# A change to a kernel

A Trainium2 kernel in Tile. Each change is traced through the code before it is run; then its result is given, and at the end why.

## The inputs

From the reference program:

~~~python
D_MODEL = 1024
BATCH = 1
SEQ = 1024
DEPTH = 2
N_CONV_LAYERS = DEPTH // 2
N_ATTN_LAYERS = DEPTH - N_CONV_LAYERS
N_HEADS = 8
HEAD_DIM = D_MODEL // (2 * N_HEADS)
V_HEAD_DIM = 2 * HEAD_DIM
CONV_WIDTH = 31
FFN_CONV_WIDTH = 3
D_FF = ((8 * D_MODEL // 3 + 255) // 256) * 256
N_BUCKETS = 32
MAX_DISTANCE = 128
MAX_EXACT = N_BUCKETS // 2
Q_BLOCK = 128
EPS = 1e-6
kernel_name = "yoco_conformer_diffattn_hybrid"
_drawn_inputs = setup_inputs
def setup_inputs(seed: int = 0) -> dict:
    key = jax.random.key(seed)
    ks = jax.random.split(key, 25)
    f32 = jnp.float32
    def nrm(k, shape, s):
        return jax.random.normal(k, shape, f32) * s
    D, F, H, A, Bn = D_MODEL, D_FF, N_HEADS, N_CONV_LAYERS, N_ATTN_LAYERS
    return {
        "x": nrm(ks[0], (BATCH, SEQ, D), 1.0),
        "c": nrm(ks[1], (BATCH, D), 1.0),
        "mod_w": nrm(ks[2], (DEPTH, D, 6 * D), D ** -0.5),
        "mod_b": nrm(ks[3], (DEPTH, 6 * D), 0.02),
        "norm_g": 1.0 + nrm(ks[4], (DEPTH, 4, D), 0.05),
        "cm_w1": nrm(ks[5], (A, D, 2 * D), D ** -0.5),
        "cm_b1": nrm(ks[6], (A, 2 * D), 0.02),
        "cm_dw": nrm(ks[7], (A, CONV_WIDTH, D), CONV_WIDTH ** -0.5),
        "cm_dwb": nrm(ks[8], (A, D), 0.02),
        "cm_ln_g": 1.0 + nrm(ks[9], (A, D), 0.05),
        "cm_ln_b": nrm(ks[10], (A, D), 0.02),
        "cm_w2": nrm(ks[11], (A, D, D), D ** -0.5),
        "cm_b2": nrm(ks[12], (A, D), 0.02),
        "kv_norm_g": 1.0 + nrm(ks[13], (D,), 0.05),
        "w_k": nrm(ks[14], (D, H * 2 * HEAD_DIM), D ** -0.5),
        "w_v": nrm(ks[15], (D, H * V_HEAD_DIM), D ** -0.5),
        "w_q": nrm(ks[16], (Bn, D, H * 2 * HEAD_DIM), D ** -0.5),
        "lam": nrm(ks[17], (Bn, 4, HEAD_DIM), 0.1),
        "subln_g": 1.0 + nrm(ks[18], (Bn, V_HEAD_DIM), 0.05),
        "w_o": nrm(ks[19], (Bn, H * V_HEAD_DIM, D), (H * V_HEAD_DIM) ** -0.5),
        "rel_bias": nrm(ks[20], (N_BUCKETS, H), 0.5),
        "ffn_w_in": nrm(ks[21], (DEPTH, D, 2 * F), D ** -0.5),
        "ffn_dw": nrm(ks[22], (DEPTH, FFN_CONV_WIDTH, 2 * F), FFN_CONV_WIDTH ** -0.5),
        "ffn_dwb": nrm(ks[23], (DEPTH, 2 * F), 0.02),
        "ffn_w_out": nrm(ks[24], (DEPTH, F, D), F ** -0.5),
    }
def setup_inputs(seed=0):
    import zlib
    import numpy as np
    out = dict(_drawn_inputs(seed))
    spreads = {}
    factors = {'cm_b1': 4.677, 'cm_ln_b': 3.483, 'lam': 3.822, 'ffn_dwb': 3.51}
    for name, (base, spread) in spreads.items():
        noise = np.random.default_rng([zlib.crc32(name.encode()), seed]).standard_normal(out[name].shape)
        drawn = base * np.exp(spread * noise) if base else spread * noise
        out[name] = __import__('jax').numpy.asarray(drawn.astype(out[name].dtype))
    for name, factor in factors.items():
        out[name] = (out[name] * factor).astype(out[name].dtype)
    return out
~~~

## The kernel

This version passes the check below. Parts that the changes do not touch are left out, as marked.

~~~python
import itertools
import math
from contextlib import ExitStack
import numpy as np
import concourse.bass as bass
import concourse.tile as tile
from concourse import mybir
from concourse.masks import make_identity
from concourse._compat import with_exitstack
F32 = mybir.dt.float32
F32R = mybir.dt.float32r
I32 = mybir.dt.int32
# ... lines 13 to 15 left out
P = 128
S = 1024
D = 1024
KC = D // P
NT = 4
HALF = 512
NH = 8
HD = 64
F = 2816
FC = F // P
CW = 31
HIST = CW - 1
EPS = 1e-6
LINIT = 0.8 - 0.6 * math.exp(-0.3)
NEG = -1e30
NRAW = 3
NW = 2
NS2 = 3
NHT = 8
NDG = 2
NXT = 2
NTAP = 3
NSG = 1
TA, TB = 7, 0
P1, P2, P3, P4 = 1, 1, 0.7, 1
BPOS = [6]
BMID = 4
GPOS = 2
XB = 0
SQA, SQB = 0, 8
NCB, CBE = 44, 60
MB = 10
AE, BE = 52, 52
FBN, WOP = 54, 6
ZB0 = 2
GW = 384
PARTS = [(0, 8), (8, 16), (16, 22)]
PARTS_LAST = [(0, 6), (6, 12), (12, 18), (18, 22)]
COLS = {}
NCOL0 = 2 * 6 * 8 + 2 * 4 * 8
_n = 0
for _name, _w in [("modb", 2 * 6 * 8), ("normg", 2 * 4 * 8), ("kvg", 8), ("b1", 16), ("dw", CW * 8),
                  ("dwb", 8), ("lng", 8), ("lnb", 8), ("fdw", 2 * 3 * 44), ("fdwb", 2 * 44), ("subg", 1)]:
# ... lines 59 to 65 stand in the diff
QS = 10
TOK = (1, 6, 2, 5, 3, 7, 4)
BANK = {1: 0, 2: 0, 6: 1, 5: 2, 3: 2, 7: 3, 4: 3}
OPEN = (1, 6, 5, 7)
BSRC = {1: (0, 0), 2: (0, 1), 3: (1, 1)}
TSRC = {5: (0, 0), 4: (0, 1), 7: (1, 0), 6: (1, 1)}
ASRC = {1: 0, 7: 1, 2: 2, 4: 3, 5: 4, 6: 5, 3: 6}
def interleave(main, *others):
    state = [[g, n, a, b, 0] for g, n, a, b in others]
    step = 0
    for _ in main:
        step += 1
        for st in state:
            g, n, a, b, done = st
            want = n if step >= b else int(n * max(0, step - a) / (b - a))
            while st[4] < want:
                if next(g, "end") == "end":
                    st[4] = 10 ** 9
                else:
                    st[4] += 1
    for st in state:
        for _ in st[0]:
            pass
def drain(g):
    for _ in g:
        pass
@with_exitstack
def trunk(ctx: ExitStack, tc: tile.TileContext, x, mw, cols, grow, w1, w2, wk, wv, wq, wo, win, wout, relb, onehot, lamr, out):
    nc = tc.nc
    V, A, G, T = nc.vector, nc.scalar, nc.gpsimd, nc.tensor
    dma = nc.sync.dma_start
    PSUM = bass.MemoryType.PSUM
    cst = ctx.enter_context(tc.tile_pool(name="cst", bufs=1))
    dr = ctx.enter_context(tc.tile_pool(name="dr", bufs=1, space=bass.MemoryType.DRAM))
    hT = ctx.enter_context(tc.tile_pool(name="hT", bufs=NHT))
    front = ExitStack()
    fc = front.enter_context(tc.tile_pool(name="fc", bufs=1))
    wp = front.enter_context(tc.tile_pool(name="wp", bufs=NW))
    big = front.enter_context(tc.tile_pool(name="big", bufs=1))
    pu = front.enter_context(tc.tile_pool(name="pu", bufs=2, space=PSUM))
    py = front.enter_context(tc.tile_pool(name="py", bufs=4, space=PSUM))
    pm = front.enter_context(tc.tile_pool(name="pm", bufs=2, space=PSUM))
    uid = [0]
    def nm(s):
        uid[0] += 1
        return f"{s}_{uid[0]}"
# ... lines 112 to 118 left out
        return pool.tile([P, 512], F32, tag=tag, name=nm(name or "P" + tag))
# ... lines 120 to 122 left out
    G.memset(ones, 1.0)
    crow = fc.tile([P, D], F32, name="crow")
    dma(out=crow, in_=grow[1].broadcast_to([P, D]))
    sv0 = cst.tile([P, NCOL0], F32, name="sv0")
    dma(out=sv0, in_=cols[:, 0:NCOL0])
# ... lines 128 to 149 left out
    def wsplit(src, mk=None):
        raw = wp.tile([P, 1024], F32, tag="raw", bufs=NRAW, name=nm("raw"))
        dma(out=raw, in_=src)
        plan["debt"] += plan["pool"]
        e = V
        if plan["debt"] >= 1.0:
            plan["debt"] -= 1.0
            e = G
        if mk is not None:
# ... lines 159 to 172 left out
    def hpair():
        return hT.tile([P, 512], F32R, tag="h", name=nm("hT")), hT.tile([P, 512], F32R, tag="l", name=nm("hT"))
# ... lines 175 to 185 left out
    def tokmm(act, wsrc, nh, evac, rows_in_turn=False, post=None):
# ... lines 187 to 196 left out
        if rows_in_turn:
            ws = [wsplit(wsrc(nh, pr)) for pr in range(n // 2)]
            for t in range(NT):
# ... lines 200 to 202 left out
                if post is not None:
# ... lines 204 to 206 left out
        for pr in range(n // 2):
            w = wsplit(wsrc(nh, pr))
            for f in (2 * pr, 2 * pr + 1):
# ... lines 210 to 214 left out
        if post is not None:
# ... lines 216 to 222 left out
    ALL = slice(0, D)
    def halfcols(nh):
        return slice(nh * 512, (nh + 1) * 512)
# ... lines 226 to 231 left out
    def transposing(xn, res, *outs, keep=None):
        for k in range(KC):
            ps = pbank(pm, "m")
            for t in range(NT):
                T.transpose(ps[:, t * P:(t + 1) * P], xn[t][:, k * P:(k + 1) * P], ident)
            for r, (mk, scale, shift) in zip(res, outs):
                hf = s2('hf')
                if shift is None:
                    A.activation(hf, ps, AF.Copy, scale=scale[:, k:k + 1])
                else:
                    A.activation(hf, ps, AF.Identity, bias=shift[:, k:k + 1], scale=scale[:, k:k + 1])
                if keep is not None:
                    dma(out=keep[k // 2][:, (k % 2) * 512:(k % 2 + 1) * 512], in_=hf)
                hi, lo = mk()
                V.tensor_copy(hi, hf)
                V.tensor_tensor(out=lo, in0=hf, in1=hi.bitcast(F32), op=ALU.subtract)
                r.append((hi, lo))
            yield
    def transposed(xn, mk, scale, shift):
        res = []
        drain(transposing(xn, [res], (mk, scale, shift)))
# ... lines 253 to 264 left out
    def load_late(y, src):
        xt = s4()
        G.tensor_copy(xt[0:1, 0:1], y[0:1, 0:1])
        dma(out=xt, in_=src)
# ... lines 269 to 288 left out
        dma(out=raw, in_=mw[l, v, k])
# ... lines 290 to 301 left out
    def mod_scale(l, v, g, r):
        yield from mod_col(l, v, r)
        mod_gain(l, g, r)
    def gate_row(l, v, g, r, gdr=None):
        m = sm(8)
        yield from mod_col(l, v, m)
        V.tensor_tensor(out=m, in0=m, in1=col("normg", (l * 4 + g) * 8, 8), op=ALU.mult)
        if gdr is None:
            gdr = dr.tile([1, D], F32, name=nm("gdr"))
        dma(out=gdr[0].rearrange("(k p) -> p k", p=P), in_=m)
        if r is not None:
# ... lines 313 to 317 left out
    def chain(*gs):
        for g in gs:
            yield from g
    xd = [[dr.tile([P, D], F32, name=f"xd{i}_{t}") for t in range(2 * NT)] for i in range(3)]
    def ffn(l, half, hT, y, gn, ss2, parts=PARTS, last=None):
        def wsrc(part):
            return lambda nh, pr: wout[l, nh, (part[0] // 2) + pr]
        for ip, part in enumerate(parts):
# ... lines 326 to 352 left out
            for nh in range(2):
                def evac(t, nh, ps):
                    sl = slice(nh * 512, (nh + 1) * 512)
# ... lines 356 to 359 left out
                def post(t, nh):
                    gated(y, t, nh, gn, ss2, G if last and nh == 1 else None)
# ... lines 362 to 364 left out
                yield from tokmm(gts, wsrc(part), nh, evac, last is not None and nh == 1 and end, post if end else None)
# ... lines 366 to 374 left out
    def glu(cv, half, c, psa, psg):
# ... lines 376 to 378 left out
        if half == 0:
            G.memset(u[:, 0:HIST], 0.0)
# ... lines 381 to 386 left out
    def conv(cv, c, u, res, csum, ntap, pool, tag):
# ... lines 388 to 402 left out
        if c == 1:
            G.tensor_tensor(out=csum, in0=res[0], in1=acc, op=ALU.add)
        elif c > 1:
            G.tensor_tensor(out=csum, in0=csum, in1=acc, op=ALU.add)
        yield
    def lnorm_stats(cs_, csum, npool, out):
# ... lines 409 to 411 left out
        for k in range(KC):
            V.scalar_tensor_tensor(out=cs_[k], in0=psm, scalar=-1.0 / D, in1=cs_[k], op0=ALU.mult, op1=ALU.add)
            if k < npool:
                sq = csum if k == 0 else s2()
                A.activation(sq, cs_[k], AF.Square)
                if k > 0:
                    G.tensor_tensor(out=csum, in0=csum, in1=sq, op=ALU.add)
# ... lines 419 to 431 left out
    def lnorm_silu(cs_, y, mk, res, pool=()):
        for k in range(KC):
            (G if k in pool else V).tensor_tensor(out=cs_[k], in0=cs_[k], in1=y, op=ALU.mult)
# ... lines 435 to 441 left out
    s_m0, sh_m0, s_f0, sh_f0, s_m1, sh_m1, s_f1, sh_f1 = [c8(f"mod{n}") for n in range(8)]
# ... lines 443 to 457 left out
    cv_open = ExitStack()
    cv = cv_open.enter_context(tc.tile_pool(name="cv", bufs=1))
# ... lines 460 to 472 left out
    trA = transposing(load_x(0), [hTs[0]], (hpair, s_m0, sh_m0))
# ... lines 474 to 497 left out
    for c in range(KC):
# ... lines 499 to 503 left out
        if mm is not None:
            nxt.append(glu(cv, 0, c + 2, *mm))
        drain(g)
        if c == XB:
            drain(transposing(load_x(1), [hTs[1]], (gpair, s_m0, sh_m0)))
# ... lines 509 to 512 left out
    dma(out=b2, in_=grow[0].broadcast_to([P, D]))
    def w2_half(half, zs, between=(), also=iter(())):
# ... lines 515 to 520 left out
        for nh in range(2):
            for _ in tokmm(zs, lambda nh, pr: w2[nh, pr], nh, evac, post=post):
# ... lines 523 to 531 left out
    drain(lnorm_silu(cA, rA[0], hpair, zA, (2, 5, 7)))
# ... lines 533 to 536 left out
    hA = transposed(xn, hpair, s_f0, sh_f0)
    cB, rB = [], []
    sumB = cv.tile([P, 512], F32, tag='csum', name='sumB')
    def conv_b():
        for c in range(KC):
            yield from conv(cv, c, us[c], cB, sumB, TB, pm, "m")
        yield from lnorm_stats(cB, sumB, SQB, rB)
    yA, ssA = ytiles("yf"), sm(8)
    f = ffn(0, 0, hA, yA, gn_f0, ssA)
# ... lines 546 to 549 left out
    xnA = residual(yA, ssA, 0, lambda t: xd[0][t], lambda t: xd[1][t])
    qd = [[dr.tile([P, 2, 512], F32, name=f"qd{h}_{half}") for half in range(2)] for h in range(NH)]
    kd = [dr.tile([P, 2, S], F32, name=f"kd{h}") for h in range(NH)]
    vd = [dr.tile([NT, P, 2, D], F32, name=f"vd{half}") for half in range(2)]
    od = [[dr.tile([P, 512], F32, name=f"od{h}_{half}") for half in range(2)] for h in range(NH)]
    rbt = cst.tile([P, NH], F32, name="rbt")
    G.memset(rbt, 0.0)
    G.memset(rbt[32:64, :], NEG)
    dma(out=rbt[0:32, :], in_=relb)
    zcol = cst.tile([P, 1], F32, name="zcol")
    G.memset(zcol, 0.0)
    gd = []
    def strips():
        oh = s4()
        dma(out=oh[:, 0:GW], in_=onehot)
        for h in range(NH):
# ... lines 566 to 568 left out
            T.matmul(ps[:, 0:GW], lhsT=lh[:, 0:P], rhs=oh[:, 0:GW], start=True, stop=True)
            st = s2()
            V.tensor_copy(st[:, 0:GW], ps[:, 0:GW])
            V.tensor_scalar(st[:, 0:GW], st[:, 0:GW], st[:, 0:1], None, op0=ALU.subtract)
            g = dr.tile([P * GW], F32, name=f"gd{h}")
            dma(out=g.rearrange("(p w) -> p w", w=GW), in_=st[:, 0:GW])
            gd.append(g)
            yield
    def qkv(half, hq, hkv, also_q=iter(()), also_v=iter(())):
        def stored(ps, scale, dst):
            hl = big.tile([P, 1024], F32R, tag="yf", bufs=4, name=nm("hl"))
            hi, lo = hl[:, 0:512], hl[:, 512:1024]
            if scale is None:
                A.copy(hi, ps)
                V.tensor_tensor(out=lo, in0=ps, in1=hi.bitcast(F32), op=ALU.subtract)
            else:
                A.activation(hi, ps, AF.Copy, scale=scale)
                V.scalar_tensor_tensor(out=lo, in0=ps, scalar=scale, in1=hi.bitcast(F32), op0=ALU.mult, op1=ALU.subtract)
            dma(out=dst, in_=hl.bitcast(F32).rearrange("p (l t) -> p l t", l=2))
        for h in range(NH):
            next(also_q, None)
            ps = pbank(pu, "u")
            featmm(ps, [wsplit(wq[h])], hq)
            stored(ps, 0.125, qd[h][half])
        for h in range(NH):
            ps = pbank(pu, "u")
            featmm(ps, [wsplit(wk[h])], hkv)
            stored(ps, None, kd[h][:, :, half * 512:(half + 1) * 512])
        def evac(t, nh, ps):
            sl = slice(nh * 512, (nh + 1) * 512)
            stored(ps, None, vd[half][t][:, :, sl])
        for nh in range(2):
            for _ in tokmm(hkv, lambda nh, pr: wv[nh, pr], nh, evac):
                next(also_v, None)
        drain(also_v)
    def two_heads(xn):
        res = [], []
        return transposing(xn, res, (hpair, s_m1, sh_m1), (gpair, col("kvg", 0, 8), None)), *res
    trA, hqA, hkvA = two_heads(xnA)
    hB_in = w2_half(1, zB, also=trA)
    cv_open.close()
    plan['pool'] = P2
    hB = []
    qkv(0, hqA, hkvA, strips(), transposing(hB_in, [hB], (hpair, s_f0, sh_f0)))
    lmt = s4()
    dma(out=lmt[:, 0:256], in_=lamr.broadcast_to([P, 256]))
# ... lines 615 to 624 left out
    def attn(at, half, ssq):
        nkb_all = (half + 1) * NT
        pend = []
        for h in range(NH):
            K = at.tile([P, 2, 512], F32R, tag="K", name=nm("K"))
            Vh = [at.tile([P, NT, P], F32R, tag=f"V{hl}", name=nm("V")) for hl in range(2)]
            BT = at.tile([P, 256], F32, tag="BT", name=nm("BT"))
            for hl in range(2):
                dma(out=K.bitcast(F32)[hl * 64:(hl + 1) * 64], in_=kd[h][:, hl, 0:512].rearrange("(c d) t -> d c t", c=2))
                dma(out=Vh[hl].bitcast(F32), in_=vd[0][:, :, hl, h * P:(h + 1) * P].rearrange("k p e -> p k e"))
            skew = gd[h][P - 1:P - 1 + P * (GW - 1)].rearrange("(p w) -> p w", w=GW - 1)
            dma(out=BT, in_=skew[:, 0:256])
            for pr in range(2):
                at_a = []
                Q = at.tile([P, 2, 2, 256], F32R, tag="Q", name=nm("Q"))
                for hl in range(2):
                    for dup in range(2):
                        dma(out=Q.bitcast(F32)[dup * 64:(dup + 1) * 64, :, hl, :],
                            in_=qd[h][half][:, hl, pr * 256:(pr + 1) * 256].rearrange("(c d) t -> d c t", c=2))
                for tq in range(2):
                    if tq == 1 and pend:
                        pend.pop()()
                    tl = 2 * pr + tq
# ... lines 648 to 659 left out
                    for c in range(2):
# ... lines 661 to 663 left out
                        for a, b in segs:
                            ps = pbank(pm, "m", "Psc")
                            for hl in range(2):
                                T.matmul(ps[:, 0:b - a], lhsT=Q[:, c, hl, tq * P:(tq + 1) * P], rhs=K[:, c, a:b],
# ... lines 668 to 692 left out
                nkb = half * NT + 2 * pr + 2
                po = pbank(pm, "m", "Pav")
                for g0 in range(0, nkb, 4):
                    g1 = min(g0 + 4, nkb)
                    ah = at.tile([P, 4, 256], F32R, tag="ah", name=nm("ah"))
                    al = at.tile([P, 4, 256], F32R, tag="al", name=nm("al"))
                    for tq in range(2):
                        ge = min(g1, nkb - 1 + tq)
                        n = ge - g0
                        sl = slice(tq * P, (tq + 1) * P)
# ... lines 703 to 708 left out
                        if ge < g1:
                            G.memset(ah.bitcast(F32)[:, n:n + 1, sl], 0.0)
                            G.memset(al.bitcast(F32)[:, n:n + 1, sl], 0.0)
# ... lines 712 to 716 left out
                o = at.tile([P, 256], F32, tag='o', name=nm('o'))
                A.copy(o, po[:, 0:256])
                dma(out=od[h][half][:, pr * 256:(pr + 1) * 256], in_=o)
                sq = at.tile([P, 256], F32, tag='sq', name=nm('sq'))
                A.activation(sq, po[:, 0:256], AF.Square)
                def sums(h=h, pr=pr, sq=sq):
                    pq = pbank(pm, "m", "Psq")
                    for t in range(2):
                        T.matmul(pq[:, t:t + 1], lhsT=sq[:, t * P:(t + 1) * P], rhs=ones[:, 0:1], start=True, stop=True,
                                 skip_group_check=True)
                    i = h * NT + 2 * pr
                    V.tensor_copy(ssq[:, i:i + 2], pq[:, 0:2])
                pend.append(sums)
                yield
        for p in pend:
            p()
    NAT = NH * 6
    def wo_norm(ssq):
        V.tensor_scalar(ssq, ssq, 1.0 / (2 * HD), EPS, op0=ALU.mult, op1=ALU.add)
        return newton(ssq, sm(NH * NT), sm(NH * NT))
    def diagonals(dg, y):
        V.tensor_tensor(out=dg.rearrange("p (t q) -> p t q", q=P), in0=ident[:, None, :].broadcast_to([P, NT, P]),
                        in1=y[:, :, None].broadcast_to([P, NT, P]), op=ALU.mult)
    def wo_pre(half, yn, mk, act):
        for h in range(NH):
            if h % 2 == 0:
                o2 = big.tile([P, 1024], F32, tag="ym", bufs=4, name=nm("o2"))
                for i in range(2):
                    dma(out=o2[:, i * 512:(i + 1) * 512], in_=od[h + i][half])
            o = o2[:, (h % 2) * 512:(h % 2 + 1) * 512]
            dg = s2("dg")
            diagonals(dg, yn[:, h * NT:(h + 1) * NT])
            ps = pbank(pm, "m")
            T.matmul(ps, lhsT=ones, rhs=dg, start=True, stop=True)
            V.scalar_tensor_tensor(out=o, in0=o, scalar=subg, in1=ps, op0=ALU.mult, op1=ALU.mult)
            hi, lo = mk()
            split(hi, lo, o)
            act.append((hi, lo))
            yield
    def wo_half(half, act, gn, also=iter(())):
        y, ss2 = ytiles("ym"), sm(8)
        def evac(t, nh, ps):
            A.copy(y[t][:, halfcols(nh)], ps)
        def post(t, nh):
            gated(y, t, nh, gn, ss2)
        for nh in range(2):
            for _ in tokmm(act, lambda nh, pr: wo[nh, pr], nh, evac, post=post):
                if nh == 1:
                    next(also, None)
                    next(also, None)
        drain(also)
# ... lines 768 to 774 stand in the diff
    def blocks(t):
        return t.rearrange("p (k two j) -> p two k j", two=2, j=P)
    def sums_t(j, u, v, st):
        dma(out=u, in_=wout[1, 0, j])
        dma(out=v, in_=wout[1, 1, j])
        yield
        u0, u1, v0, v1 = u[:, 0:512], u[:, 512:1024], v[:, 0:512], v[:, 512:1024]
        for o, a, b in ((u0, v0, u0), (v0, v1, v0), (v1, v1, u0), (u1, u1, v1)):
            G.tensor_tensor(out=o, in0=a, in1=b, op=ALU.subtract)
            yield
        st(ftd[j][0], u)
        st(ftd[j][1], v)
    def sums_s(q, x, y, s, st):
        dma(out=y, in_=win[1, q + FC])
        yield
        (x0, x1), (y0, y1) = [[blocks(t)[:, i] for i in range(2)] for t in (x, y)]
        s_ = s.rearrange("p (k j) -> p k j", j=P)
        G.tensor_tensor(out=s_, in0=y0, in1=y1, op=ALU.add)
        yield
        G.tensor_tensor(out=y0, in0=x0, in1=y0, op=ALU.subtract)
        yield
        G.tensor_tensor(out=x0, in0=s_, in1=x0, op=ALU.subtract)
        yield
        G.tensor_tensor(out=x1, in0=x1, in1=x0, op=ALU.subtract)
        st(sxd[q], x)
        st(syd[q], y)
        st(s1d[q], s)
        yield
    def front_sums(js, qs):
        def p4():
            return pre_.tile([P, 1024], F32, tag="p4", bufs=NPRE, name=nm("p4"))
        held = []
        def st(out, in_):
            held.append((out, in_))
        def flush(n):
            while len(held) > n:
                o, i = held.pop(0)
                dma(out=o, in_=i)
        for j in js:
            g = sums_t(j, p4(), p4(), st)
            next(g)
            flush(0)
            yield
            yield from g
        for q in qs:
            x = p4()
            dma(out=x, in_=win[1, q])
            g = sums_s(q, x, p4(), pre_.tile([P, 512], F32, tag="p2", bufs=NPRE // 2, name=nm("p2")), st)
            next(g)
            flush(0)
# ... lines 825 to 831 stand in the diff
    gn_m1 = grow_tile()
    plan['pool'] = P3
    f = ffn(0, 1, hB, yB, gn_f0, ssB)
    interleave(itertools.islice(f, 60), (attn(at, 0, ssqA), NAT, 0, AE),
               (chain(gate_row(1, 2, 1, gn_m1, gd_m1), mod_scale(1, 4, 2, s_f1), mod_col(1, 3, sh_f1),
                       gate_row(1, 5, 3, None, gd_f1)), 32, 0, 60), (front_sums(range(FC // 2), range(QS, FC)), 5 * (FC // 2) + 6 * (FC - QS), 0, 60))
    ynA = wo_norm(ssqA)
    actA = []
    alongside(f, wo_pre(0, ynA, gpair, actA))
# ... lines 841 to 849 stand in the diff
    ab = att.enter_context(tc.tile_pool(name="ab", bufs=1, reuse_waits="tile"))
    psc = att.enter_context(tc.tile_pool(name="psc", bufs=2, space=PSUM, reuse_waits="tile"))
    ptr = att.enter_context(tc.tile_pool(name="ptr", bufs=1, space=PSUM, reuse_waits="tile"))
    pav = att.enter_context(tc.tile_pool(name="pav", bufs=1, space=PSUM, reuse_waits="tile"))
    pf = att.enter_context(tc.tile_pool(name="pf", bufs=1, space=PSUM, reuse_waits="tile"))
# ... lines 855 to 861 stand in the diff
    def wpair():
        return w2k("wh", F32R), w2k("wl", F32R)
    def opair():
        return [opool[0].tile([P, 512], F32R, tag="o", bufs=NHS, name=nm("op")) for _ in range(2)]
    def bsm(n):
        return back.tile([P, n], F32, tag=f"sm{n}", bufs=6, name=nm("sm"))
    def bank(name="P"):
        return bpool[0].tile([P, 512], F32, tag="b", bufs=8, name=nm(name))
    def bnewton(v, n):
        y, t = bsm(n), bsm(n)
        return newton(v, y, t)
    def brms(ss, n):
        V.tensor_scalar(ss, ss, 1.0 / D, EPS, op0=ALU.mult, op1=ALU.add)
        return bnewton(ss, n)
    bplan = {"pool": 0.0, "debt": 0.0}
    def eng():
        bplan["debt"] += bplan["pool"]
        if bplan["debt"] >= 1.0:
            bplan["debt"] -= 1.0
            return G
        return V
    def split_by(hi, lo, src, e):
        A.copy(hi, src)
        e.tensor_tensor(out=lo, in0=src, in1=hi.bitcast(F32), op=ALU.subtract)
    def loaded(src, mk, e=None):
        r = b2k("raw")
        dma(out=r, in_=src)
        pr = mk()
        split_by(*pr, r, e or eng())
        return pr
    def bsquare(src, acc):
        junk = back.tile([P, 1024], mybir.dt.bfloat16, tag="s", bufs=NSS, name=nm("junk"))
        A.activation(junk[:, 0:src.shape[1]], src, AF.Square, accum_out=acc)
    H = {p: [] for p in range(1, 8)}
    H[1], H[2] = hA[0::2], hA[1::2]
    v4 = lambda t: t.rearrange("p (k j) -> p k j", j=P)
    fdx = [dr.tile([P, D], F32, name=f"fdx{q}") for q in range(FC)]
    class First:
        def __init__(self):
            self.u, self.pairs, self.raws = 0, {}, {}
        def load(self, q):
            if q < FC:
                x = b4k("rx")
                dma(out=x, in_=win[1, q])
                self.raws[q] = x
        def prep(self, q, e=None):
            if q >= FC:
                return
            x = self.raws[q]
            for i in range(2):
                hi, lo = wpair()
                src = blocks(x)[:, i]
                split_by(v4(hi), v4(lo), src, e or G)
                self.pairs[q, i] = hi, lo
        def sums(self, q):
            x = self.raws.pop(q)
            if q < QS:
                yield from sums_s(q, x, b4k("ry"), b2k("S"), lambda o, i: store(o, i, 2))
        def unit(self, mk):
            q, i = divmod(self.u, 2)
            self.u += 1
            if q >= FC:
                return
            if i == 0:
                self.ps, self.x = mk(), b4k("X")
            hi, lo = self.pairs.pop((q, i))
            ps = self.ps
            for j in range(4):
                ah, al = H[1 + i][j]
                w, v = hi[:, j * P:(j + 1) * P], lo[:, j * P:(j + 1) * P]
                T.matmul(ps, lhsT=w, rhs=ah, start=(i == 0 and j == 0), stop=False, skip_group_check=True)
                T.matmul(ps, lhsT=w, rhs=al, start=False, stop=False, skip_group_check=True)
                T.matmul(ps, lhsT=v, rhs=ah, start=False, stop=(j == 3), skip_group_check=True)
            A.copy(self.x[:, (1 - i) * 512:(2 - i) * 512], ps)
            if i == 1:
                store(fdx[q], self.x)
    first = First()
    bg = []
    waiting = []
    now = [None]
    def store(out, in_, steps=1):
        if now[0] is None:
            dma(out=out, in_=in_)
        else:
            waiting.append((now[0] + steps, out, in_))
    def stores(step):
        now[0] = step
        due = [w for w in waiting if step is None or w[0] <= step]
        waiting[:] = [w for w in waiting if step is not None and w[0] > step]
        for _, o, i in due:
            dma(out=o, in_=i)
    def tick(n=1):
        for _ in range(n):
            while bg and next(bg[0], "end") == "end":
                bg.pop(0)
    NTL = NH * NT
# ... lines 958 to 983 stand in the diff
            for half in range(2):
                dma(out=Vh[hl].bitcast(F32)[:, half * NT:(half + 1) * NT, :],
                    in_=vd[half][:, :, hl, h * P:(h + 1) * P].rearrange("k p e -> p k e"))
        VV[h] = Vh
    def scores(i, c):
        h, tl = divmod(i, NT)
        n = (NT + tl + 1) * P
        K, Q = KQ[h]
        ps = psc.tile([P, 1024], F32, tag="sc", name=nm("Psc"))
        for a, b in ((0, 512), (512, max(n, 768))):
            for hl in range(2):
                T.matmul(ps[:, a:b], lhsT=Q[c][:, hl * 512 + tl * P:hl * 512 + (tl + 1) * P], rhs=K[c][:, a:b],
                         start=(hl == 0), stop=(hl == 1))
        SC[i, c] = ps
    def maxima(i):
        h, tl = divmod(i, NT)
        n = (NT + tl + 1) * P
        mx = bsm(2)
        for c in range(2):
            p = ab.tile([P, 1024], F32, tag=f"p{c}", bufs=4 - 2 * c, name=nm("p"))
            V.tensor_tensor_reduce(out=p[:, 0:n], in0=SC.pop((i, c))[:, 0:n], in1=BW[h % 2][:, 1024 - n:1024], scale=-1.0,
                                   scalar=3e38, op0=ALU.add, op1=ALU.min, accum_out=mx[:, c:c + 1])
            PT[i, c] = p
        MX[i] = mx, bsm(1)
    def exps(i):
        n = (NT + i % NT + 1) * P
        mx, r1 = MX[i]
        for c in range(2):
            p = PT[i, c]
            A.activation(p[:, 0:n], p[:, 0:n], AF.Exp, bias=mx[:, c:c + 1], scale=-1.0,
                         accum_out=r0[:, i:i + 1] if c == 0 else r1)
    def difference(i):
        n = (NT + i % NT + 1) * P
        mx, r1 = MX.pop(i)
        V.reciprocal(r1, r1)
        V.scalar_tensor_tensor(out=r1, in0=r0[:, i:i + 1], scalar=neglam, in1=r1, op0=ALU.mult, op1=ALU.mult)
        p, p1 = PT[i, 0], PT.pop((i, 1))
        V.scalar_tensor_tensor(out=p[:, 0:n], in0=p1[:, 0:n], scalar=r1, in1=p[:, 0:n], op0=ALU.mult, op1=ALU.add)
    def turned(i):
        h, tl = divmod(i, NT)
        pr, tq = divmod(tl, 2)
        ah, al = AV[pr]
        nb = NT + tl + 1
        pt = ptr.tile([P, 1024], F32, tag="tr", name=nm("Ptr"))
        p = PT.pop((i, 0))
        for kb in range(nb):
            T.transpose(pt[:, kb * P:(kb + 1) * P], p[:, kb * P:(kb + 1) * P], ident)
        A.copy(ah[:, 0:nb, tq * P:(tq + 1) * P], v4(pt[:, 0:nb * P]))
        TR[i] = pt
    def turned_lo(i):
        h, tl = divmod(i, NT)
        pr, tq = divmod(tl, 2)
        nb = NT + tl + 1
        ah, al = AV[pr]
        sl = slice(tq * P, (tq + 1) * P)
        V.tensor_tensor(out=al[:, 0:nb, sl], in0=v4(TR.pop(i)[:, 0:nb * P]), in1=ah.bitcast(F32)[:, 0:nb, sl], op=ALU.subtract)
    def values(h, pr):
        ah, al = AV[pr]
        nkb = NT + 2 * pr + 2
        po = pav.tile([P, 512], F32, tag="av", name=nm("Pav"))
        Vh = VV[h]
        for kb in range(nkb):
            T.matmul(po[:, 0:256], lhsT=Vh[0][:, kb, :], rhs=ah[:, kb, :], start=(kb == 0), stop=False, skip_group_check=True)
            T.matmul(po[:, 0:256], lhsT=Vh[0][:, kb, :], rhs=al[:, kb, :], start=False, stop=False, skip_group_check=True)
# ... lines 1048 to 1054 stand in the diff
    def squares(po, sq):
        for t in range(2):
            T.matmul(po[:, 256 + t:257 + t], lhsT=sq[:, t * P:(t + 1) * P], rhs=ones[:, 0:1], start=True, stop=True,
                     skip_group_check=True)
    def fbank():
        return pf.tile([P, 512], F32, tag="f", name=nm("Pf"))
    def more(i):
        if i < 4 or i > 32 or i % 2 == 1:
            one_more(fbank)
        tick(2)
    def one_more(mk):
        first.unit(mk)
        if first.u % 2 == 0:
            q = first.u // 2
            if q < FC:
                first.load(q + 1)
                first.prep(q)
# ... lines 1072 to 1078 stand in the diff
    first.load(1)
    first.prep(0)
    bg.append(first.sums(0))
    pairs = {}
    for i in range(NTL + 5):
        if i % NT == 1 and i // NT + 1 < NH:
            load_kq(i // NT + 1)
        if i % NT == 0 and i < NTL:
            load_v(i // NT)
        stores(i)
        if i < NTL:
            maxima(i)
        if 0 <= i - 2 < NTL:
            turned(i - 2)
        if i < NTL:
            exps(i)
        if i + 1 < NTL:
            scores(i + 1, 0)
            scores(i + 1, 1)
        t = i - 3
        if i % 2 == 0 and 0 <= t < NTL:
            pairs[t] = values(t // NT, (t % NT) // 2)
        if t - 1 in pairs:
            squares(*pairs[t - 1])
        more(i)
        if 0 <= i - 2 < NTL:
            turned_lo(i - 2)
        if 0 <= i - 1 < NTL:
            difference(i - 1)
        if t - 1 in pairs:
            V.tensor_copy(ss[:, t - 2:t], pairs.pop(t - 1)[0][:, 256:258])
    stores(None)
    v = bsm(NTL)
    V.scalar_tensor_tensor(out=v, in0=r0, scalar=2.0 * HD * EPS, in1=r0, op0=ALU.mult, op1=ALU.mult)
    V.tensor_tensor(out=v, in0=ss, in1=v, op=ALU.add)
# ... lines 1114 to 1119 stand in the diff
    def row_pair(src):
        res = []
        for nh in range(2):
            t = w2k("gn")
            dma(out=t, in_=src[:, nh * 512:(nh + 1) * 512].broadcast_to([P, 512]))
            res.append(t)
        return res
    def bresidual(y, ts, ss2, n2, xin, xout, norm=True):
        n = len(ts)
        ss = bsm(n)
        V.tensor_tensor(out=ss, in0=ss2[:, ts[0]:ts[0] + n], in1=ss2[:, n2 + ts[0]:n2 + ts[0] + n], op=ALU.add)
        r = brms(ss, n)
        yield
        s1 = bsm(n)
        for i, t in enumerate(ts):
            for nh in range(2):
                xt = b2k("xt")
                dma(out=xt, in_=xin(t)[:, halfcols(nh)])
                a = y[t][:, halfcols(nh)]
                V.scalar_tensor_tensor(out=a, in0=a, scalar=r[:, i:i + 1], in1=xt, op0=ALU.mult, op1=ALU.add)
                if not norm:
                    dma(out=xout(t)[:, halfcols(nh)], in_=a)
            if norm:
                dma(out=xout(t), in_=y[t])
                bsquare(y[t], s1[:, i:i + 1])
            yield
        if norm:
            r = brms(s1, n)
            for i, t in enumerate(ts):
                V.tensor_scalar(y[t], y[t], r[:, i:i + 1], None, op0=ALU.mult)
            yield
    gn = b4k("gn")
    dma(out=gn, in_=gd_m1.broadcast_to([P, D]))
    act = []
    def wo_act():
        h = len(act)
        o, dg = b2k("o"), b2k("dg")
        dma(out=o, in_=od[h][1])
        diagonals(dg, yn[:, h * NT:(h + 1) * NT])
        ps = bank("Pn")
        T.matmul(ps, lhsT=ones, rhs=dg, start=True, stop=True)
        V.scalar_tensor_tensor(out=o, in0=o, scalar=subs, in1=ps, op0=ALU.mult, op1=ALU.mult)
        act.append(opair())
        split_by(*act[-1], o, V)
    y, ss2 = [b4k("y") for _ in range(NT)], bsm(8)
    def wo_weights(nh, pr):
        raw = b4k("wo")
        dma(out=raw, in_=wo[nh, pr])
        res = [wpair(), wpair()]
        for i in range(2):
            split_by(*res[i], raw[:, i * 512:(i + 1) * 512], G if i else V)
# ... lines 1171 to 1185 left out
    for nh in range(2):
        ps = [bank("Py") for _ in range(NT)]
        for pr in range(4 if nh == 0 else 2):
            w = wo_weights(nh, pr)
            for f in range(2):
                if len(act) < NH:
                    wo_act()
                for t in range(NT):
                    wo_mm(ps, t, 2 * pr + f, w[f])
# ... lines 1195 to 1197 left out
                wo_post(t, nh, ps)
    w = [wo_weights(1, pr) for pr in (2, 3)]
    for t in range(NT):
        for f in range(4, NH):
            wo_mm(ps, t, f, w[f // 2 - 2][f % 2])
        wo_post(t, 1, ps)
        tick(1)
    for _ in range(2):
        one_more(bank)
    for ts in ((0, 1), (2, 3)):
        one_more(bank)
        one_more(bank)
        drain(bresidual(y, ts, ss2, NT, lambda t: xd[1][NT + t], lambda t: xd[2][NT + t]))
    def bsub(o, a, b, e=None):
        (e or V).tensor_tensor(out=o, in0=a, in1=b, op=ALU.subtract)
    for kp in range(4):
        z = b4k("Z")
        dma(out=z, in_=hfd[kp])
        z1, z2 = z[:, 0:512], z[:, 512:1024]
        zz = [b2k("zz"), b2k("zz")]
        for two in range(2):
            k = 2 * kp + two
            ps = bank("Pt")
            for t in range(NT):
                T.transpose(ps[:, t * P:(t + 1) * P], y[t][:, k * P:(k + 1) * P], ident)
            A.activation(zz[two], ps, AF.Identity, bias=sh_f1[:, k:k + 1], scale=s_f1[:, k:k + 1])
        def put(i, src):
            pr = opair()
            split_by(*pr, src, V)
            H[i].append(pr)
        bsub(z1, zz[0], z1)
        bsub(zz[0], zz[1], zz[0])
        put(3, zz[1])
        bsub(zz[1], zz[1], z1)
        put(6, zz[1])
        bsub(z2, z2, zz[1])
        put(5, z1)
        put(7, zz[0])
        put(4, z2)
        for _ in range(3):
            one_more(bank)
        tick(2)
    while first.u < 2 * FC:
        one_more(bank)
    while bg:
        tick()
    fad = [[dr.tile([P, D], F32, name=f"fad{j}_{i}") for i in range(2)]
           + [dr.tile([P, 512], F32, name=f"fad{j}_{i}") for i in range(2, 5)] for j in range(FC // 2)]
    def prep_s(g0, g1, dst):
        dma(out=dst[0][:, 0:512], in_=g0[:, 0:512])
        dma(out=dst[1], in_=g1)
        a, b = b2k("S"), b2k("S")
        G.tensor_tensor(out=a, in0=g0[:, 512:1024], in1=g1[:, 512:1024], op=ALU.add)
        yield
        bsub(b, a, g0[:, 0:512], G)
        yield
        bsub(g0[:, 512:1024], g0[:, 0:512], g0[:, 512:1024], G)
        dma(out=dst[0][:, 512:1024], in_=g0[:, 512:1024])
        yield
        c = b2k("S")
        bsub(c, g1[:, 0:512], b, G)
        for i, t in enumerate((a, b, c)):
            dma(out=dst[2 + i], in_=t)
    G0 = {}
    def ffn_done(q, X, Y):
        ts = []
        for ch, src in ((q, X), (q + FC, Y)):
            w = [col("fdw", (3 + j) * 44 + ch) for j in range(3)]
            t = b4k("tap")
            A.activation(t, src, AF.Identity, bias=col("fdwb", 44 + ch), scale=w[2])
            yield
            V.scalar_tensor_tensor(out=t[:, 1:], in0=src[:, 0:1023], scalar=w[1], in1=t[:, 1:], op0=ALU.mult, op1=ALU.add)
            yield
            V.scalar_tensor_tensor(out=t[:, 2:], in0=src[:, 0:1022], scalar=w[0], in1=t[:, 2:], op0=ALU.mult, op1=ALU.add)
            yield
            ts.append(t)
        tg, tv = ts
        A.activation(tg, tg, AF.Silu)
        yield
        V.tensor_tensor(out=tv, in0=tg, in1=tv, op=ALU.mult)
        yield
        if q % 2 == 0:
            G0[q] = tv
        else:
            yield from prep_s(G0.pop(q - 1), tv, fad[q // 2])
    steps = [(q + d, p) for q in range(FC + 1) for d, p in ((0, 6), (-1, 4), (0, 5), (0, 7), (0, 3)) if 0 <= q + d < FC]
    srcs, prs, outs, banks = {}, {}, {}, {}
    made = 0
    def fprep(q, p):
        if p == 6:
            X, Y, S = b4k("sx"), b4k("sy"), b2k("S1")
            dma(out=X, in_=sxd[q])
            dma(out=S, in_=s1d[q])
            dma(out=Y, in_=syd[q])
            srcs[q] = {6: blocks(X)[:, 0], 3: blocks(X)[:, 1], 7: blocks(Y)[:, 0], 4: blocks(Y)[:, 1], 5: v4(S)}
            x = b4k("X")
# ... lines 1294 to 1298 left out
    for at_, (q, p) in enumerate(steps):
# ... lines 1300 to 1303 left out
        X, Y = outs[q]
        if p == 6:
            banks[q, 0] = bank("Pf")
            Y = outs[q][1] = b4k("Y")
# ... lines 1308 to 1338 left out
    def pre(t, nh):
# ... lines 1340 to 1343 left out
    def fin(t, nh):
        bg.append(pre(t, nh))
# ... lines 1346 to 1371 left out
    def tevac(p, t, ps):
        o, a, f = EV[p]
        if a is None:
# ... lines 1375 to 1377 left out
        if f is not None:
# ... lines 1379 to 1381 left out
    for p in TOK:
# ... lines 1383 to 1386 left out
        for j in range(jm):
            if (p, j) == (TOK[0], n - 1 - LAT):
# ... lines 1389 to 1391 left out
                y += [b4k("y") for _ in range(8)]
# ... lines 1393 to 1409 left out
def _tables():
    d = 255 - np.arange(GW)
# ... lines 1412 to 1415 left out
    oh = np.zeros((P, GW), np.float32)
    oh[bucket[d >= 0], np.arange(GW)[d >= 0]] = 1.0
# ... lines 1418 to 1422 left out
def kernel(**inputs):
    import concourse.bacc as _bacc
    from concourse.bass_utils import run_bass_kernel_spmd as _run
# ... lines 1426 to 1461 left out
    return r.results[0]["out_0_dram"].reshape(1, S, D)
~~~

## The check

Each version is built for the chip and then run in the instruction-level simulator with its race detector on. The run must end, and the outputs must be finite and agree with the reference within bounds. A version can fail by a data race, a semaphore race, a deadlock, NaN or inf, wrong values, a read of memory that it has not written, or a refusal by the build. The simulator fills memory that was never written with NaN and refuses most reads of bytes that still belong to an earlier tile. Tile gives a tile its slot at its first write; tiles of one tag take their slots in the order in which the code first writes them, while other ready work may be reordered; a deadlock over slots is found when the kernel is built.

## Change 1, to the kernel above

~~~diff
--- before.py
+++ after.py
@@ -59,7 +59,7 @@
     COLS[_name] = _n
     _n += _w
 NCOL = _n
-NWS, NSS, NQ, NHS = 12, 6, 13, 40
+NWS, NSS, NQ, NKQ, NHS = 12, 6, 5, 8, 40
 LA = 5
 LAT = 4
 NPRE = 4
@@ -768,7 +768,8 @@
         return residual(y, ss2, half, lambda t: xd[1][t], lambda t: xd[2][t])
     subg = cst.tile([P, 1], F32, name="subg")
     V.tensor_scalar(subg, col("subg"), 1.0 - LINIT, None, op0=ALU.mult)
-    at = front.enter_context(tc.tile_pool(name="at", bufs=1))
+    first_half = front.enter_context(ExitStack())
+    at = first_half.enter_context(tc.tile_pool(name="at", bufs=1))
     ftd = [[dr.tile([P, D], F32, name=f"ftd{j}_{i}") for i in range(2)] for j in range(FC // 2)]
     sxd, syd = [[dr.tile([P, D], F32, name=f"{n}{q}") for q in range(FC)] for n in ("sxd", "syd")]
     s1d = [dr.tile([P, 512], F32, name=f"s1d{q}") for q in range(FC)]
@@ -825,7 +826,7 @@
             yield
             yield from g
         flush(0)
-    pre_ = front.enter_context(tc.tile_pool(name="pre", bufs=1))
+    pre_ = first_half.enter_context(tc.tile_pool(name="pre", bufs=1))
     gd_m1, gd_f1 = [dr.tile([1, D], F32, name=f"gdrow{n}") for n in range(2)]
     yB, ssB = ytiles("yf"), sm(8)
     ssqA = at.tile([P, NH * NT], F32, tag="ssq", name="ssqA")
@@ -841,9 +842,33 @@
     xnB = residual(yB, ssB, 1, lambda t: xd[0][t], lambda t: xd[1][t])
     trB, hqB, hkvB = two_heads(xnB)
     xnA = wo_half(0, actA, gn_m1, trB)
+    first_half.close()
+    kqp = ctx.enter_context(tc.tile_pool(name="kqp", bufs=1, side="right", reuse_waits="tile"))
+    strips_ = ctx.enter_context(ExitStack())
+    bwp = strips_.enter_context(tc.tile_pool(name="bwp", bufs=1, side="right", reuse_waits="tile"))
+    KQ = {}
+    BW = [bwp.tile([P, 1024], F32, name=f"BW{i}") for i in range(2)]
+    for b in BW:
+        G.memset(b[:, 0:768], 0.0)
+    def kq_tile():
+        return kqp.tile([P, 1024], F32R, tag="kq", bufs=NKQ, name=nm("kq"))
+    def load_kq(h):
+        K = [kq_tile(), kq_tile()]
+        Q = [kq_tile(), kq_tile()]
+        for c in range(2):
+            rows = slice(c * HD, (c + 1) * HD)
+            for i in range(2):
+                dma(out=Q[c].bitcast(F32)[i * HD:(i + 1) * HD, :], in_=qd[h][1][rows].rearrange("p l t -> p (l t)"))
+                dma(out=K[c].bitcast(F32)[i * HD:(i + 1) * HD, :], in_=kd[h][rows, i, :])
+        skew = gd[h][P - 1:P - 1 + P * (GW - 1)].rearrange("(p w) -> p w", w=GW - 1)
+        dma(out=BW[h % 2][:, 768:1024], in_=skew[:, 0:256])
+        KQ[h] = K, Q
+    def then_kq(g):
+        load_kq(0)
+        yield from g
     hA = []
     hfd = [dr.tile([P, D], F32, name=f"hfd{j}") for j in range(4)]
-    qkv(1, hqB, hkvB, also_v=transposing(xnA, [hA], (hpair, s_f1, sh_f1), keep=hfd))
+    qkv(1, hqB, hkvB, also_v=then_kq(transposing(xnA, [hA], (hpair, s_f1, sh_f1), keep=hfd)))
     front.close()
     back = ctx.enter_context(tc.tile_pool(name="back", bufs=1, reuse_waits="tile"))
     att = ExitStack()
@@ -855,7 +880,12 @@
     opool, bpool = [None], [None]
     def b2k(name="s"):
         return back.tile([P, 512], F32, tag="s", bufs=NSS, name=nm(name))
+    nq = [None]
     def b4k(name="q", dt=F32):
+        if nq[0] is not None:
+            nq[0] += 1
+            if nq[0] % (NQ + NKQ) >= NQ:
+                return kqp.tile([P, 1024], dt, tag="kq", bufs=NKQ, name=nm(name))
         return back.tile([P, 1024], dt, tag="q", bufs=NQ, name=nm(name))
     def w2k(name="w", dt=F32):
         return back.tile([P, 512], dt, tag="w", bufs=NWS, name=nm(name))
@@ -958,26 +988,12 @@
     r0 = ab.tile([P, NTL], F32, name="r0")
     subs = back.tile([P, 1], F32, name="subs")
     V.tensor_scalar(subs, subg, math.sqrt(2.0 * HD), None, op0=ALU.mult)
-    BW = [ab.tile([P, 1024], F32, name=f"BW{i}") for i in range(2)]
-    for b in BW:
-        G.memset(b[:, 0:768], 0.0)
-    KQ, VV, SC, PT, MX, TR = {}, {}, {}, {}, {}, {}
+    VV, SC, PT, MX, TR = {}, {}, {}, {}, {}
     AV = [[ab.tile([P, 6 + 2 * pr, 256], F32R, name=f"a{k}{pr}") for k in range(2)] for pr in range(2)]
     for pr in range(2):
         for a in AV[pr]:
             G.memset(a.bitcast(F32)[:, 5 + 2 * pr, 0:P], 0.0)
     ss = ab.tile([P, NTL], F32, name="ss")
-    def load_kq(h):
-        K = [b4k("K", F32R), b4k("K", F32R)]
-        Q = [b4k("Q", F32R), b4k("Q", F32R)]
-        for c in range(2):
-            rows = slice(c * HD, (c + 1) * HD)
-            for i in range(2):
-                dma(out=Q[c].bitcast(F32)[i * HD:(i + 1) * HD, :], in_=qd[h][1][rows].rearrange("p l t -> p (l t)"))
-                dma(out=K[c].bitcast(F32)[i * HD:(i + 1) * HD, :], in_=kd[h][rows, i, :])
-        skew = gd[h][P - 1:P - 1 + P * (GW - 1)].rearrange("(p w) -> p w", w=GW - 1)
-        dma(out=BW[h % 2][:, 768:1024], in_=skew[:, 0:256])
-        KQ[h] = K, Q
     def load_v(h):
         Vh = [ab.tile([P, 8, P], F32R, tag=f"V{hl}", bufs=2, name=nm("V")) for hl in range(2)]
         for hl in range(2):
@@ -1048,7 +1064,7 @@
             T.matmul(po[:, 0:256], lhsT=Vh[1][:, kb, :], rhs=ah[:, kb, :], start=False, stop=(kb == nkb - 1), skip_group_check=True)
         o = b2k("o")
         A.copy(o[:, 0:256], po[:, 0:256])
-        store(od[h][1][:, pr * 256:(pr + 1) * 256], o[:, 0:256])
+        store(od[h][1][:, pr * 256:(pr + 1) * 256], o[:, 0:256], 2)
         sq = b2k("sq")
         A.activation(sq[:, 0:256], po[:, 0:256], AF.Square)
         return po, sq
@@ -1072,7 +1088,6 @@
                 bg.append(first.sums(q))
     inorder = tc.manual_schedule()
     inorder.__enter__()
-    load_kq(0)
     first.load(0)
     scores(0, 0)
     scores(0, 1)
@@ -1114,6 +1129,8 @@
     yn = bnewton(v, NTL)
     inorder.__exit__(None, None, None)
     att.close()
+    strips_.close()
+    nq[0] = NQ - 1
     opool[0] = ctx.enter_context(tc.tile_pool(name="op", bufs=1, reuse_waits="tile"))
     bpool[0] = ctx.enter_context(tc.tile_pool(name="bp", bufs=1, space=PSUM, reuse_waits="tile"))
     bplan["pool"] = 0.4
~~~

### Trace

1. The hunks, in order.
- Constants: `NQ` goes from 13 to 5, and `NKQ = 8` is new.
- `at` moves into a new stack `first_half`, nested in `front`.
- `pre_` moves into the same stack.
- After `wo_half(0, ...)`: `first_half.close()`, then new right-side SBUF pools `kqp` (tag "kq", 8 slots of [P,1024]) and `bwp` (two `BW` tiles with their memsets). `load_kq` moves here and draws on `kq_tile()`. `load_kq(0)` now runs inside `also_v` of `qkv(1, ...)`.
- `b4k` gains the counter `nq`, which sends some tiles to tag "kq".
- The old `BW`, `KQ` and `load_kq` are removed from the attention section.
- The `od[h][1]` store in `values` is deferred 2 steps instead of 1 (tag "s").
- The old `load_kq(0)` inside the manual schedule is removed.
- After attention: `strips_.close()` and `nq[0] = NQ - 1`.

2. Closing `first_half`. Is any tile of `at` or `pre_` used afterwards? `ssqA` is consumed by `wo_norm(ssqA)`, and `interleave` drains both `attn` and `front_sums` before returning. Of the pools opened on `front`, `at` and `pre_` are the last printed, so closing them before `front.close()` keeps stack order. On the right side `bwp` opens after `kqp` and closes before it. These lifetimes nest.

3. Space during `qkv(1)`. Added per partition: 8 × 4 KiB + 2 × 4 KiB = 40 KiB. Freed: `pre_` holds 4 × 4 KiB ("p4") + 2 × 2 KiB ("p2") = 20 KiB. At least 43 KiB is freed against 40 KiB taken.

4. Space afterwards. Attention held 13 × 4 + 8 (`BW` in `ab`) = 60 KiB; now 5 × 4 + 32 + 8 = 60 KiB. After attention 52 KiB becomes 20 + 32 = 52 KiB. The totals are equal, split across two sides.

5. The moved `load_kq(0)`. It reads `qd[0][1]`, `kd[0][rows, i, :]` (all 1024 columns) and `gd[0]`. Are they written first? `then_kq` is a generator, so its body starts at the first `next(also_v, None)`, which stands in the V loop. The loops `stored(ps, 0.125, qd[h][half])` and `stored(ps, None, kd[h][:, :, half * 512:(half + 1) * 512])` for half 1 come earlier in the same call. Half 0 of `kd` and all of `gd` come from `qkv(0, ..., strips(), ...)`. The Trainium skill's "DMA: Bandwidth & Descriptors" warns that one queue does not order two DMAs; here the sources are DRAM tiles whose read-after-write Tile guards with semaphores, and the writes are traced before the reads.

6. Yield count. `load_kq(0)` and the first `transposing` step share one `next`, so `hA` and `hfd` fill at the same pace, and `drain(also_v)` completes them.

7. `BW`. `G.memset(b[:, 0:768], 0.0)` precedes the DMA into `[:, 768:1024]`. `maxima` reads `BW[h % 2][:, 1024 - n:1024]` with n from 640 to 1024, bytes covered by those two writers. `load_kq(h+1)` at i = 4h+1 writes the other tile, last read by `maxima(4h-1)`. The last read, `maxima(31)`, comes before `strips_.close()`.

8. Tag "kq" during attention. Four tiles per head, 8 slots. Head 0 takes four, head 1 (i=1) the other four. Head 2 loads at i=5; head 0's last reader is `scores(3, c)`, issued at i=2. Head 7 loads at i=25 and head 5's last scores were issued at i=22. Every reuse follows the release in program order.

9. Tag "q" during attention, now 5 slots for rx, ry and X. Earlier these shared 13 with up to 8 K/Q tiles. `more(i)` calls `one_more` at i = 0,1,2,3,5,7,..., and always `tick(2)`. `sums_s` takes six calls: the `y` load, four subtractions (the fourth queues stores at +2), and the ending call.
- Before the loop: rx0, rx1.
- i=0: X0, ry0 (4 live).
- i=1: X0 store due at 2; rx2 (5 live).
- i=2: `stores(2)` frees X0; X1 takes it. The fourth subtraction of sums(0) queues rx0 and ry0 for 4; the second tick ends sums(0) and starts sums(1), needing ry1.

10. Count at that point: rx0, ry0, rx1, rx2, X1 and ry1 would be 6 against 5. The passing code had 8 K/Q tiles plus these, 14 against 13, so the count needs checking. Calls on sums(0): i=0 gives the load and the add; i=1 gives two subtractions; i=2 gives the last subtraction, then the ending call, after which the `while` runs sums(1) and issues `dma(out=y, ...)`. The tick count stands. The error lies in `more`: the printed `one_more` appends `first.sums(q)` under `if q < FC`, at i=1 for q=1, which also stands.

11. Resolution through the passing code's occupancy. At i=2 `scores(3, c)` precedes `more(2)`, so head 0's four tiles were free by then: 13 − 4 = 9 slots for these six. The passing code had slack that the new split removes, since freed K/Q slots now stay in "kq" while `nq[0]` is None. The count of 6 is therefore consistent with 13 and exceeds 5.

12. Can ry1 still get a slot? Candidates: rx0 and ry0 are released only by stores issued at `stores(4)`; X1 is written at i=2 and 3 and stored at `stores(4)`; rx1 needs the subtractions of sums(1), which read ry1; rx2 is read by `prep(2)` at i=3 and by sums(2) later. All stores use `dma = nc.sync.dma_start`, the queue of the ry1 load. Inside `tc.manual_schedule()` (named `inorder`) the ry1 load sits ahead of them, and same-tag order is fixed by the code.

13. Check on the slots of step 9. `first.load(q + 1)` at i=1 has q = 2 // 2 = 1, giving rx2. X1 comes from `unit` u=2 at i=2, before `tick(2)`. X0 was stored at now 1 + 1 = 2. One line matters: the context shows `bg.append(first.sums(q))` indented under `if q < FC`, agreeing with the order used. Five tiles are held when ry1 is written, none releasable before i=4.

14. The `od` store at +2. It prolongs `o` in tag "s" (6 slots) from i=4 to 6. Alongside: `sq`, `S` tiles and small junk tiles, about 4 live. `stores(None)` flushes the rest before `wo_act` reads `od[h][1]`. This is not a limit.

15. After attention. With `nq` starting at 4, counts 5 to 12 go to "kq" and 13 to 17 to "q", a rotation over 13 slots. F32 and F32R tiles are both 4 KiB. Whether lifetimes fit depends on lines left out, and this stage comes after step 12.

16. Weighing. Data order, space and shapes close; the riskiest new read, `load_kq(0)`, is closed by its place after the K loop. The open finding is six live "q" tiles against five at i=2, with the freeing stores traced later on the same queue in a manual schedule. Should the stores due at step 4 be allowed past the blocked load, the cycle dissolves, since their inputs (sums(0) on GpSimd, unit u=3 with pairs from `prep(1)`) do not need ry1, and the version would pass. In written order it cannot dissolve. The forecast is a slot deadlock found at build.

Verdict before the run: it deadlocks (chance of passing: 35 in 100).

### Result

The version deadlocked.

~~~text
DeadlockException: Deadlock detected!
Tile ry_2508_13312 (needed by I-13314, InstDMACopy from kernel.py::789) is waiting for a slot of tag 'q' of pool 'back' (bufs=5); all of that tag's slots are held by X_2507_13297, rx_2464_13146, rx_2467_13158, rx_2494_13255, ry_2482_13207.
If the tiles on a line above must be live at the same time, raise bufs= for their tag or give some of them another tag.
  line 1476, in kernel: with tile.TileContext(nc) as tc:
~~~

## Trying a fix

Steps 10 and 12 found it: `ry_2508` is ry1; `X_2507` is X1; `rx_2464`, `rx_2467`, `rx_2494` and `ry_2482` are rx0, rx1, rx2 and ry0, against `NQ` = 5. Repair: earlier stores and a later ry, because rx3 at i=3 collides too.

~~~diff
--- before.py
+++ after.py
@@ -947,5 +947,7 @@
             x = self.raws.pop(q)
             if q < QS:
-                yield from sums_s(q, x, b4k("ry"), b2k("S"), lambda o, i: store(o, i, 2))
+                yield from sums_s(q, x, b4k("ry"), b2k("S"), lambda o, i: store(o, i, 1))
+                while any(w[1] is s1d[q] for w in waiting):
+                    yield
         def unit(self, mk):
             q, i = divmod(self.u, 2)
~~~

The stores of sums(0) now go out at i=3, before rx3, and ry1 follows them. Recounted through i=36, tag "q" peaks at five, at i=1, 2, 3, 5, 7 and 11. sums(9) still ends inside the loop, so the later `b4k` rotation and the space are unchanged. The risk left is that rotation after attention, which rests partly on left-out lines and has not yet been reached. Chance of passing: 72 in 100.

The patched version passed the check.

The run confirms that the slot deadlock is gone and that the later `b4k` rotation builds and computes rightly in the simulator; the patched version was not run on a chip. The patch cures the fault and keeps all of the change. By count the new wait holds back ry at i=2, 5, 8 and 11, giving up that early load. At i=2, 5 and 11 all five "q" slots are held; at i=8 only four are, so there it holds back a load that had a slot. Neither the wait nor the earlier stores was run alone.

## Why change 1 failed

The message gives the rule: tiles of one tag that are live together must fit its `bufs`. The deadlock bears out the rest: under `tc.manual_schedule()` a load waiting for a slot cannot be freed by a store written later on its queue. Before the change, K and Q drew on the same tag, so the slots that `scores(3, c)` freed at i=2 served the sums as well. With `kqp` apart, they cannot.

On a chip. The build stops while the instructions are being ordered, so no program exists and nothing reaches a chip.

The trace in hindsight. Steps 10 to 12 decided it: six live "q" tiles against five at i=2. Step 9 is false in "four subtractions": `sums_s` has one add and three subtractions; its six-call count stands. Step 10's "The error lies in `more`" is false: there was no error, and step 11 resolves 14 against 13 as 10 against 13. The first result settles step 16's doubt: the stores due at step 4 did not pass the blocked load. Step 12 guessed the ordering under `tc.manual_schedule()`. In step 14 "small junk tiles" is wrong: a `junk` tile fills a whole 2 KiB slot, and no printed line of the attention loop calls `bsquare`. Steps 2 and 15 rested on left-out lines; the patched version leaves the rotation of step 15 as it was, and it passed.

To carry over. When a change splits one pool tag into two, count the peak of live tiles for each new tag step by step, since slots freed in one no longer serve the other. Inside a manual schedule with deferred stores, count a tile as held until the step at which its store is written.
